# A change to a kernel

A Trainium2 kernel in raw Bass. Each change is traced through the code before it is run; then its result is given, and at the end why.

## The inputs

From the reference program:

~~~python
D_MODEL = 1024
BATCH = 1
SEQ = 256
DEPTH = 1
GRID_W = 64
CTX_LEN = 256
D_MIX = D_MODEL
D_FOURIER = D_MIX // 4
FOURIER_GROUPS = 4
D_FG = D_FOURIER // FOURIER_GROUPS
HEAD_DIM = 64
NA_HEADS = (D_MIX // 2) // HEAD_DIM
D_NA = NA_HEADS * HEAD_DIM
D_CONV = D_MIX - D_FOURIER - D_NA
CONV_WIDTH = 3
D_IN_PROJ = D_FOURIER + 3 * D_NA + 3 * D_CONV
NA_KH = 8
NA_KW = 16
NA_QB = 16
NA_KB = 32
N_GROUPS = 4
EXPERTS_PER_GROUP = 8
N_EXPERTS = N_GROUPS * EXPERTS_PER_GROUP
TOP_K = 2
D_EXPERT = 512
EPS = 1e-6
NEG_INF = -1e30
DEPTH_2 = 4
N_HEADS = D_MODEL // HEAD_DIM
SWA_KV_HEADS = max(1, N_HEADS // 8)
N_MIXERS = 3
SB_BLOCK = 128
MOBA_BLOCK = 256
MOBA_TOPK = 3
MOBA_QCHUNK = 16
SWA_WINDOW = 128
ROPE_THETA = 10000.0
D_FF = -(-8 * D_MODEL // (3 * 256)) * 256
_drawn_inputs = setup_inputs
def setup_inputs(seed=0):
    out = dict(first_inputs(seed))
    for name, value in second_inputs(seed + 1).items():
        if name != "x":
            out[name + "_2"] = value
    return out
def setup_inputs(seed=0):
    import zlib
    import numpy as np
    out = dict(_drawn_inputs(seed))
    spreads = {}
    factors = {'norm2': 2.68,
     'rpb': 8.0,
     'b_rg': 8.0,
     'b_re': 5.396,
     'norm_gain_2': 4.065,
     'moba_qk_gain_2': 8.0,
     'swa_qk_gain_2': 8.0,
     'swa_sinks_2': 200.0}
    for name, (base, spread) in spreads.items():
        noise = np.random.default_rng([zlib.crc32(name.encode()), seed]).standard_normal(out[name].shape)
        drawn = base * np.exp(spread * noise) if base else spread * noise
        out[name] = __import__('jax').numpy.asarray(drawn.astype(out[name].dtype))
    for name, factor in factors.items():
        out[name] = (out[name] * factor).astype(out[name].dtype)
    return out
~~~

## The kernel

This version passes the check below. Parts that the changes do not touch are left out, as marked.

~~~python
from contextlib import ExitStack
import numpy as np
import concourse.bass as bass
from concourse import mybir
F32 = mybir.dt.float32
F32R = mybir.dt.float32r
ALU = mybir.AluOpType
ACT = mybir.ActivationFunctionType
AX = mybir.AxisListType
P = 128
D = 1024
KT = D // P
T = 256
TT = T // P
HD = 64
SCALE = HD ** -0.5
# ... lines 17 to 21 left out
PAIRS = D // (2 * HD)
# ... lines 23 to 30 left out
RING = 3
SLOT = 4096
TRI = 3 * P
LAYERS = 4
CAP = 32
PACK = 2
# ... lines 37 to 43 stand in the diff
    CONST[_name] = (_at, _at + _n)
    _at += _n
N_CONST = _at
N_FIRST = CONST["headones"][0]
VEC = {}
_at = 0
for _name, _n in (("c", KT * 2), ("c2", KT), ("norm1", KT), ("norm2", KT), ("normf", KT), ("w_conv", 2 * 3),
                  ("b_ada", MODS), ("gains2", LAYERS * 2 * KT), ("b_ada2", LAYERS * MODS), ("qk_moba", 2),
                  ("qk_swa", 2), ("sinks", 8 * PAIRS), ("b_route", G + E)):
# ... lines 53 to 62 left out
FIRST = {}
_at = 0
for _name, _n, _ in PHASES:
    FIRST[_name] = _at
    _at += _n
def build(nc, ins, out, subs=2 + 2 * LAYERS):
# ... lines 69 to 71 left out
    with ctx:
        offset = {}
# ... lines 74 to 78 left out
        def sem(name):
            return ctx.enter_context(nc.semaphore(name))
        const = sb("const_sb", [P, N_CONST])
# ... lines 82 to 90 left out
        mixT = sb("mixT", [P, KT, T])
        work = sb("work", [P, 3, 4 * 2 * T])
# ... lines 93 to 101 left out
        vv = sb("vv", [P, 4, P])
        stat = sb("stat", [P, 8, 4])
# ... lines 104 to 112 left out
        bank = [ctx.enter_context(nc.psum_tensor(f"bank{i}", [P, 512], F32)) for i in range(8)]
# ... lines 114 to 119 stand in the diff
        flat = lambda t: t[:, :, :].rearrange("p k t -> p (k t)")
        parts = (0, 7, 14, 18, FT)
        def split_views(ring, xsq, xn, hT, mixT, work, qk, qn, qr, vv):
            v = {"xsq": xsq, "hT": hT}
            v["whi"] = [(mixT if f < 2 else xn)[:, 4 * (f % 2):4 * (f % 2) + 4, :].rearrange("p a (b n) -> p (a b) n", n=P) for f in range(4)]
# ... lines 125 to 129 left out
            v["w_gu"] = lambda n, f: ring[n % RING][:, :].rearrange("p (k n) -> p k n", k=KT)[:, :, f * P:(f + 1) * P]
            v["w_down"] = lambda n, f: ring[n % RING][:, parts[f] * P:parts[f + 1] * P]
            return v
        full = split_views(ring, xsq, xn, hT, mixT, work, qk, qn, qr, vv)
        part = split_views([as_parts(f"ring{s}", [P, SLOT]) for s in range(RING)],
# ... lines 135 to 140 stand in the diff
        pick = flat(mixT)[:, 0:TT * PACK * CAP].rearrange("p (t n) -> p t n", t=TT)
        spread = flat(mixT)[:, T:2 * T].rearrange("p (t n) -> p t n", t=TT)
        spreadT = flat(mixT)[:, 2 * T:3 * T]
        ye = flat(mixT)[:, 3 * T:4 * T]
# ... lines 145 to 150 left out
        bias = b16.rearrange("p (q h) n -> p q h n", q=TT)
        def cst(name, lo=0, n=None):
            a, b = CONST[name]
            return const[:, a + lo:(a + lo + n) if n else b]
# ... lines 155 to 157 left out
        landed = [sem(f"landed{s}") for s in range(RING)]
        used = [sem(f"used{s}") for s in range(RING)]
        loaded, const_loaded, rest_loaded, ctx_loaded, x_loaded, bias_loaded, side_loaded, head_loaded, head_used = (
            sem(n) for n in ("loaded", "const_loaded", "rest_loaded", "ctx_loaded", "x_loaded", "bias_loaded", "side_loaded", "head_loaded", "head_used"))
        ada_landed = [sem(f"ada_landed{s}") for s in range(3)]
# ... lines 163 to 165 left out
        sq_ready, ssq_done, ln_ms, rinv_ready, xn_ready, h_ready = (
            sem(n) for n in ("sq_ready", "ssq_done", "ln_ms", "rinv_ready", "xn_ready", "h_ready"))
        y_done, x_done = sem("y_done"), sem("x_done")
        bias_masked = sem("bias_masked")
        mix_proj, mix_act, mix_dve, dft_pe, dft_act = (sem(n) for n in ("mix_proj", "mix_act", "mix_dve", "dft_pe", "dft_act"))
        na = {n: sem("na_" + n) for n in (
            "qk_proj", "qk_ready", "v_ready", "scores", "s_ready", "mx", "m_ready", "e_ready", "rs", "p_ready",
            "t_done", "pt_act", "pt_dve", "o_done", "o_ready", "ada_row", "ada_done", "ada_ready")}
        sk = {n: sem("sb_" + n) for n in (
            "qk_proj", "qk_ready", "v_ready", "scores", "zm_ready", "abs", "exp", "ln", "sp_ready", "suffix",
            "w_ready", "a_ready", "o_done", "o_ready")}
        sf = {n: sem("sf_" + n) for n in (
# ... lines 178 to 180 left out
        sw = {n: sem("sw_" + n) for n in ("k_proj", "squared", "sin_ready", "k_ready")}
        route_done, route_act, route_step, hot_ready, top_ready, sel_ready, ranked, win_ready = (
            sem(n) for n in ("route_done", "route_act", "route_step", "hot_ready", "top_ready", "sel_ready", "ranked", "win_ready"))
        tok_turned, tok_act, tok_dve, zeroed, y_sum = (sem(n) for n in ("tok_turned", "tok_act", "tok_dve", "zeroed", "y_sum"))
        comb_turned, comb_ready, comb_sel, comb_bc, moe_gu, moe_silu, moe_mul, moe_hid = (
            sem(n) for n in ("comb_turned", "comb_ready", "comb_sel", "comb_bc", "moe_gu", "moe_silu", "moe_mul", "moe_hid"))
# ... lines 187 to 192 stand in the diff
        stored = sem("stored")
# ... lines 194 to 198 left out
        def wait_chunk(eng, n, r=0):
            eng.wait_ge(landed[n % RING], 16 * (n // RING + 1) + 16 * r)
        def wait_used(eng, n, r=0):
            eng.wait_ge(used[n % RING], n // RING + 1 + r)
# ... lines 203 to 214 left out
        def moe_branches(eng, expert, packed, before=None):
# ... lines 216 to 231 left out
        def group(j):
            return j * 2 // PAIRS
        GROUP = 3
        GROUPS = {"attn": ((6, 0), (6, T), (7, 0), (7, T)), "pairs": ((0, 0), (0, T), (2, 0), (2, T)),
                  "ffn": ((6, 0), (6, T), (7, 0), (7, T)), "down": ((4, 0), (4, T), (0, 0), (0, T)),
                  "norm2": ((1, 0), (1, T), (2, 0), (2, T)), "final": ((0, 0), (0, T), (1, 0), (1, T))}
        def group_bank(place, c):
            b, at = GROUPS[place][c]
# ... lines 240 to 294 left out
        def _(pe):
# ... lines 296 to 302 left out
            def project(dst, w, lo, h, ready=None):
                for k in range(KT):
                    if ready is not None:
                        pe.wait_ge(h_ready, ready + k + 1)
                    m = mm(dst, w[:, k, lo:lo + P], h[:, k, :], start=k == 0, stop=k == KT - 1)
                return m
# ... lines 309 to 313 left out
            def split_product(dst, w, x, start, stop):
                for a, b in ((0, 0), (0, 1), (1, 0)):
                    m = mm(dst, w[a], x[b], start=start and (a, b) == (0, 0), stop=stop and a == 1)
# ... lines 317 to 333 stand in the diff
                n = FIRST["out_0"] + d // 4
                if d % 4 == 0 and k0 == 0:
                    wait_chunk(pe, n)
                b, at = MIX_TILES[d]
                for k in MIX_ORDER[k0:k1]:
# ... lines 339 to 345 stand in the diff
                           start=i == 0, stop=i == len(tiles) - 1, skip_group_check=True)
                return m
            def tri(kt):
                return ((0, T), (0, T)) if kt == 0 else ((P, T), (T, TRI))
# ... lines 350 to 356 left out
            def ada(n, dst, r=0):
                wait_chunk(pe, n, r)
                four_tiles(dst, c_wide, chunk3(n, 512)).then_inc(used[n % RING], 1)
# ... lines 360 to 448 left out
                            m = nc.tensor.transpose(bank[4 + c][:, kt * P:(kt + 1) * P], prob[:, c, kt * P:(kt + 1) * P], cst("ident"))
# ... lines 450 to 488 left out
            if subs > 1:
# ... lines 490 to 495 left out
                        m = nc.tensor.transpose(bank[4 + 2 * t + k // 4][:, k % 4 * P:(k % 4 + 1) * P], hT[:, k, t * P:(t + 1) * P], cst("ident"))
# ... lines 497 to 499 left out
                sel = [rt[:, 2, t, :] for t in range(TT)]
# ... lines 501 to 549 left out
                            m = nc.tensor.transpose(bank[3][:, t * P:(t + 1) * P], spread[:, t, :], cst("ident"))
# ... lines 551 to 554 left out
                        nc.tensor.transpose(bank[2][:, 0:P], he, cst("ident")).then_inc(e_turned, 1)
# ... lines 556 to 568 left out
                def expert(e):
# ... lines 570 to 573 left out
                    for f in range(FT_E):
                        if f == 3:
                            pe.wait_ge(moe_hid, 4 * e + 1)
                        for half in range(2):
                            for k in range(KT):
                                at = f * T + half * P
# ... lines 580 to 594 left out
                        m = nc.tensor.transpose(bank[0][0:E, t * P:(t + 1) * P], comb[:, t, :], cst("ident"))
# ... lines 596 to 601 left out
            for i in layers:
# ... lines 603 to 608 left out
                def sb_pair(step, r, first=False, last=False):
                    j = step + RING * r + base
                    n = n0 + step
                    if not last:
                        wait_chunk(pe, n, r)
                        w = chunk3(n, 3 * P)
                        project(bank[0][:, 0:T], w, 0, hT, x0 if first else None)
                        project(bank[0][:, T:2 * T], w, P, hT).then_inc(sk["qk_proj"], 1)
                    if last:
                        group_rows(4 * i + 3, "pairs")
# ... lines 619 to 625 stand in the diff
                        m.then_inc(sk["suffix"], 1)
                    if not last:
                        pe.wait_ge(sk["v_ready"], j)
                        rows(bank[1][:, 0:T].rearrange("p (t n) -> p t n", t=TT), w, 2 * P, P, hT).then_inc(used[n % RING], 1)
                    if not first:
# ... lines 631 to 637 stand in the diff
                        for h in range(2):
                            hp = slice(64 * h, 64 * h + 64)
                            mm(bank[4 + h][:, 0:T], qk[hp, T:T + P], qk[hp, 0:T], start=True, stop=True)
                            m = mm(bank[4 + h][:, T:TRI], qk[hp, T + P:2 * T], qk[hp, P:T], start=True, stop=True)
                        m.then_inc(sk["scores"], 1)
                def sf_pair(step, r, first=False, last=False):
# ... lines 644 to 658 left out
                    if not last:
                        project(bank[0][:, T:2 * T], w, P, hT).then_inc(sf["qk_proj"], 1)
# ... lines 661 to 665 left out
                        rows(v2, w, 2 * P, P, hT, 1, 2).then_inc(used[n % RING], 1)
                    if not first:
# ... lines 668 to 674 stand in the diff
                        mm(bank[2][:, :], cst("rot"), qn[:, :], start=True, stop=True).then_inc(sf["rot"], 1)
                    if not first:
                        pe.wait_ge(sf["v_ready"], j)
# ... lines 678 to 684 stand in the diff
                    wait_chunk(pe, n)
                    w = chunk3(n, 3 * P)
                    project(bank[0][:, 0:T], w, 0, hT, x0)
                    project(bank[0][:, T:2 * T], w, P, hT).then_inc(sw["k_proj"], 1)
                    rows(bank[1][:, 0:T].rearrange("p (t n) -> p t n", t=TT), w, 2 * P, P, hT).then_inc(used[n % RING], 1)
                    pe.wait_ge(sw["squared"], 1)
                    mm(bank[2][:, :], cst("headones"), xsq[:, 0:2, :], start=True, stop=True).then_inc(sf["ssum"], 1)
                def swa_query(j, k0, k1):
# ... lines 693 to 698 left out
                    if k1 == KT:
                        m.then_inc(used[n % RING] if j % 4 == 3 else sf["qk_proj"], 1)
# ... lines 701 to 706 left out
                def swa_scores(j):
                    pe.wait_ge(sf["qr_ready"], base + j + 1)
                    for h in range(2):
                        hp = slice(64 * h, 64 * h + 64)
                        mm(bank[4 + h][:, 0:P], qr[hp, 0:P], kr[hp, group(j), 0:P], start=True, stop=True)
                        m = mm(bank[4 + h][:, P:TRI], qr[hp, P:T], kr[hp, group(j), :], start=True, stop=True)
                    m.then_inc(sf["scores"], 1)
                def swa_turn(j):
# ... lines 715 to 721 stand in the diff
                    pe.wait_ge(sf["pt_dve"], base + j + 1)
                    if j > 0:
                        pe.wait_ge(sf["o_ready"], base + j)
# ... lines 725 to 731 stand in the diff
                    swa_keys()
# ... lines 733 to 741 left out
                    for j in range(1, PAIRS + 2):
# ... lines 743 to 754 left out
                        if j < PAIRS:
                            swa_square_sum(j)
                        if j >= 2:
# ... lines 758 to 764 stand in the diff
                    group_columns(4 * i + 2, "attn")
# ... lines 766 to 773 stand in the diff
                if i + 1 in layers:
                    group_rows(4 * i + 4, "ffn")
                n0 = FIRST[f"gu_{i}"]
                def gate_up(step, r):
# ... lines 778 to 781 left out
                    for f in range(4):
# ... lines 783 to 789 left out
                        m.then_inc(tile_done if f < 3 else used[n % RING], 1)
# ... lines 791 to 800 left out
                def down(step, r):
# ... lines 802 to 805 left out
                    for f in range(4):
                        pe.wait_ge(w_lo, 4 * split_count(i, step, True) + f + 1 + 4 * RING * r)
                        for k in range(parts[f], parts[f + 1]):
                            if step == 0:
                                pe.wait_ge(f_lo, GU * i + k // 2 + 1)
                            at = (k - parts[f]) * P
# ... lines 812 to 820 left out
        def _(act):
            A = nc.scalar.activation
            def copy(o, i):
                return nc.scalar.copy(o, i)
# ... lines 825 to 911 left out
            if subs > 1:
# ... lines 913 to 924 left out
                def pack(p, first=False, last=False):
                    for h in range(PACK):
# ... lines 927 to 930 left out
                        copy(spreadT, bank[3][:, 0:T]).then_inc(spread_taken, 1)
                        wait_used(act, n0 + 2, e)
                        copy(ye, bank[2][:, T:2 * T]).then_inc(y_taken, 1)
                def expert(e):
                    for f in range(FT_E):
# ... lines 936 to 939 left out
                        A(gact[f % 3][:, 0, :], bank[f % 3][:, 0:T], ACT.Silu).then_inc(moe_silu, 1)
# ... lines 941 to 944 left out
            for i in layers:
# ... lines 946 to 949 left out
                act.wait_ge(mods_ready, 3 + 2 * i)
# ... lines 951 to 974 stand in the diff
                        act.wait_ge(sf["m_ready"], j)
                        for h in range(2):
# ... lines 977 to 986 stand in the diff
                        copy(qk[:, :], bank[0][:, :]).then_inc(sf["raw"], 1)
                        A(xsq[:, 0:2, :], b2, ACT.Square).then_inc(sf["raw"], 1)
                        act.wait_ge(sf["ssum"], j + 1)
                        A(xn[:, 0:2, :], bank[2][:, :].rearrange("p (t n) -> p t n", t=2), ACT.Ln, scale=1.0 / HD,
                          bias=cst("eps")).then_inc(sf["ln"], 1)
                        act.wait_ge(sf["ln"], j + 1)
# ... lines 993 to 1001 stand in the diff
                    act.wait_ge(sf["ln"], base + n)
                    A(dst, dst_ln, ACT.Exp, scale=-0.5).then_inc(sf["rinv"], 1)
                def swa_raw(j):
                    if j % 4 == 3:
                        wait_used(act, FIRST["qs"] + j // 4)
                    else:
                        act.wait_ge(sf["qk_proj"], base + j - j // 4 + 1)
                    copy(qk[:, j % 2 * T:(j % 2 + 1) * T], bank[j % 2][:, 0:T])
                    A(xsq[:, 0, :], bank[j % 2][:, 0:T], ACT.Square).then_inc(sw["squared"], 1)
                def swa_exp(j):
                    act.wait_ge(sf["m_ready"], base + j + 1)
# ... lines 1013 to 1019 stand in the diff
                    act.wait_ge(sw["k_proj"], 1)
                    copy(k_raw, bank[0][:, :])
                    A(xsq[:, 0:2, :], pair_of(bank[0]), ACT.Square).then_inc(sw["squared"], 1)
                    swa_inverse(1, pair_of(bank[2]), xn[:, 0:2, :], xn[:, 2:4, :])
                    swa_raw(0)
                    swa_inverse(2, bank[2][:, 0:T], xn[:, 0, :], xn[:, 2, :])
# ... lines 1026 to 1041 stand in the diff
                    pair = sb_pair if KINDS[i] == "sb" else sf_pair
                    pair(0, 0, first=True)
# ... lines 1044 to 1049 stand in the diff
                n0 = FIRST[f"gu_{i}"]
                n1 = FIRST[f"down_{i}"]
                def split(step, r, f, down=False):
# ... lines 1053 to 1057 left out
                    copy((part["whd"] if down else part["whi"])[f], (full["w_down"] if down else full["w_gu"])(n, f)).then_inc(w_hi, 1)
                def silu(step, r):
                    s = step % RING
                    wait_used(act, n0 + step, r)
                    A(gact[s][:, :, :], bank[2 * s][:, :].rearrange("p (t n) -> p t n", t=2), ACT.Silu).then_inc(ffn_silu, 1)
# ... lines 1063 to 1107 left out
        def _(dve):
# ... lines 1109 to 1184 left out
                    V.tensor_reduce(stat[:, 0, :], soft[:, :, :], AX.X, ALU.max).then_inc(na["mx"], 1)
# ... lines 1186 to 1223 left out
            def take_mods(g, place):
# ... lines 1225 to 1229 left out
                if part_of % 2:
                    dve.wait_ge(mods_taken, g + 1)
                    half = part_of // 2
                    at = 3 * KT * half + KT
                    V.scalar_tensor_tensor(gain[:, 2 * half, :], mod[:, at:at + KT], 1.0, vc("gains2", (2 * i + half) * KT, KT),
                                           ALU.add, ALU.mult).then_inc(mods_ready, 1)
            if subs > 1:
# ... lines 1237 to 1319 left out
                def expert(e):
                    V.tensor_scalar(comb_e[:, :], combT[:, :], const[0:E, bass.ds(CONST["ident"][0] + e, 1)], None,
                                    ALU.mult).then_inc(comb_sel, 1)
                    for f in range(FT_E):
# ... lines 1324 to 1326 left out
                        if f == 0:
                            dve.wait_ge(comb_bc, e + 1)
                            wait_used(dve, FIRST["moe"] + 2 - RING, e)
                        V.tensor_tensor(hid[:, f, :], gact[f % 3][:, 1, :], bank[3][:, 0:T], ALU.mult).then_inc(moe_hid, 1)
                moe_branches(dve, expert, packed, take_comb)
                wait_used(dve, FIRST["moe"] + 3 * E - 1)
                for d in range(KT):
                    V.scalar_tensor_tensor(xT[:, d, :], bank[4 + d // 2][:, (d % 2) * T:(d % 2 + 1) * T],
                                           mod[:, 5 * KT + d:5 * KT + d + 1], xT[:, d, :], ALU.mult, ALU.add).then_inc(x_done, 1)
                normalise(3)
                take_mods(1, "final")
            for i in layers:
# ... lines 1339 to 1344 stand in the diff
                    wait_used(dve, n0 + step, r)
                    V.tensor_copy(vv[:, 0:2, :], bank[1][:, 0:T].rearrange("p (t n) -> p t n", t=TT)).then_inc(k["v_ready"], 1)
                def sb_pair(step, r, first=False, last=False):
                    j = step + RING * r + base
                    mask = cst("mask_sb")
# ... lines 1350 to 1366 stand in the diff
                    mask = cst("mask_" + kind)
# ... lines 1368 to 1378 stand in the diff
                        V.tensor_tensor(stat[:, 0, :], stat[:, 6, :], snk, ALU.max).then_inc(sf["rs"], 1)
                        dve.wait_ge(sf["rs"], 3 * j - 2)
                        V.tensor_scalar(stat[:, 1, :], stat[:, 0, :], -1.0, None, ALU.mult).then_inc(sf["m_ready"], 1)
                        V.tensor_tensor(stat[:, 4, :], snk, stat[:, 0, :], ALU.subtract).then_inc(sf["sink_in"], 1)
                        dve.wait_ge(sf["e_ready"], j)
                        V.tensor_tensor(stat[:, 7, :], stat[:, 2, :], stat[:, 5, :], ALU.add).then_inc(sf["rs"], 1)
                        dve.wait_ge(sf["rs"], 3 * j - 1)
# ... lines 1386 to 1394 stand in the diff
                            V.scalar_tensor_tensor(qn[:, c * T:(c + 1) * T], qk[:, c * T:(c + 1) * T], vc("qk_" + kind, c, 1),
                                                   xn[:, 2 + c, :], ALU.mult, ALU.mult).then_inc(sf["qn_ready"], 1)
                        dve.wait_ge(sf["qn_ready"], 2 * j + 2)
                        V.tensor_tensor(xn[:, 4:6, :], qn[:, :].rearrange("p (c n) -> p c n", c=2),
# ... lines 1399 to 1405 stand in the diff
                                        cst("sin").unsqueeze(1).broadcast_to([P, 2, T]), ALU.mult).then_inc(sf["rope"], 1)
                        dve.wait_ge(sf["rope"], 2 * j + 2)
# ... lines 1408 to 1413 stand in the diff
                                           ALU.mult, ALU.mult).then_inc(sf["qn_ready"], 1)
                    dve.wait_ge(sf["qn_ready"], 2 * base + j + 2)
                    V.tensor_tensor(xn[:, 4, :], qn[:, 0:T], cst("cos"), ALU.mult).then_inc(sf["rope"], 1)
                def swa_turned(j):
# ... lines 1418 to 1421 left out
                    V.tensor_tensor(qr[:, 0:T], xn[:, 4, :], xn[:, 6, :], ALU.add).then_inc(sf["qr_ready"], 1)
# ... lines 1423 to 1433 stand in the diff
                    V.tensor_scalar(stat[:, 1, :], stat[:, 0, :], -1.0, None, ALU.mult).then_inc(sf["m_ready"], 1)
                    V.tensor_tensor(stat[:, 4, :], vc("sinks", 4 * j, 4), stat[:, 0, :], ALU.subtract).then_inc(sf["sink_in"], 1)
                def swa_scale(j):
                    dve.wait_ge(sf["e_ready"], base + j + 1)
                    V.tensor_tensor(stat[:, 7, :], stat[:, 2, :], stat[:, 5, :], ALU.add).then_inc(sf["rs"], 1)
                    dve.wait_ge(sf["rs"], 3 * base + 3 * j + 2)
# ... lines 1440 to 1447 stand in the diff
                    for g in range(2):
# ... lines 1449 to 1454 left out
                    wait_used(dve, FIRST["kv"])
                    V.tensor_copy(vv[:, 0:2, :], bank[1][:, 0:T].rearrange("p (t n) -> p t n", t=TT)).then_inc(sf["v_ready"], 1)
# ... lines 1457 to 1461 left out
                    V.tensor_tensor(kr[:, :, :], xn[:, 4:6, :], xn[:, 6:8, :], ALU.add).then_inc(sw["k_ready"], 1)
# ... lines 1463 to 1465 left out
                    for j in range(1, PAIRS + 2):
# ... lines 1467 to 1479 stand in the diff
                    pair = sb_pair if KINDS[i] == "sb" else sf_pair
                    pair(0, 0, first=True)
                    take_mods(4 * i + 2, "attn")
                    steps(dve, 1, PAIRS, pair)
                    pair(PAIRS, 0, last=True)
# ... lines 1485 to 1490 stand in the diff
                    break
                def split(step, r, f, down=False):
                    dve.wait_ge(w_hi, 4 * split_count(i, step, down) + f + 1 + 4 * RING * r)
                    n = FIRST[f"down_{i}" if down else f"gu_{i}"] + step
# ... lines 1495 to 1497 left out
                        m = V.tensor_tensor(part["w_gu"](n, f), full["w_gu"](n, f), part["whi"][f].bitcast(F32), ALU.subtract)
# ... lines 1499 to 1549 left out
def constants():
    i, t = np.arange(P), np.arange(T)
    col = {}
# ... lines 1553 to 1568 left out
    sb = [k < q, k + P < q[:, P:]]
# ... lines 1570 to 1577 left out
    dft = np.stack([np.cos(w), np.sin(w)], 1).reshape(TT, P, 2, T)
# ... lines 1579 to 1582 left out
    col["cd"] = np.where(same, np.cos(w) * norm, 0.0)
    col["sd"] = np.where(same, -np.sin(w) * norm, 0.0)
    col["iota"] = np.broadcast_to(np.arange(P) % CAP, (P, P))
    col["before"] = i[:, None] < i[None, :]
# ... lines 1587 to 1592 stand in the diff
    return out
def cols(v):
# ... lines 1595 to 1664 left out
~~~

## The check

Each version is built for the chip and then run in the instruction-level simulator with its race detector on. The run must end, and the outputs must be finite and agree with the reference within bounds. A version can fail by a data race, a semaphore race, a deadlock, NaN or inf, wrong values, a read of memory that it has not written, or a refusal by the build. The simulator fills memory that was never written with NaN and refuses most reads of bytes that still belong to an earlier tile.

## Change 1, to the kernel above

~~~diff
--- before.py
+++ after.py
@@ -37,7 +37,7 @@
 KINDS = ("sb", "moba", "swa", "sb")
 CONST = {}
 _at = 0
-for _name, _n in (("ident", P), ("ones", P), ("sel", 4), ("eps", 1), ("zero", 1),
+for _name, _n in (("ident", P), ("ones", P), ("sel", 4), ("eps", 1), ("zero", 1), ("spare", 2),
                   ("headones", P), ("rot", P), ("suffix", P), ("cos", T), ("sin", T),
                   ("mask_sb", TRI), ("mask_moba", TRI), ("mask_swa", TRI), ("mask_na", T),
                   ("dft", TT * 2 * T), ("cd", P), ("sd", P), ("iota", P), ("before", P)):
@@ -114,6 +114,9 @@
         soft = work[:, 0, :].rearrange("p (c n) -> p c n", c=4)
         prob = work[:, 1, :].rearrange("p (c n) -> p c n", c=4)
         probT = work[:, 2, :].rearrange("p (h n) -> p h n", h=2)
+        soft_l = work[:, :, :].rearrange("p k t -> p (k t)")[:, 0:4 * TRI].rearrange("p (c n) -> p c n", c=4)
+        prob_l = work[:, :, :].rearrange("p k t -> p (k t)")[:, 4 * TRI:8 * TRI].rearrange("p (c n) -> p c n", c=4)
+        probT_l = work[:, :, :].rearrange("p k t -> p (k t)")[:, 8 * TRI:10 * TRI].rearrange("p (c n) -> p c n", c=2)
         rt = work[:, 0, 0:12 * TT * E].rearrange("p (i t e) -> p i t e", i=12, t=TT)
         lnms = xn[:, KT - 1, :]
         rinv2 = [qn[:, 0:T], rinv[:, :]]
@@ -135,6 +138,12 @@
                            *(as_parts(n, [P, KT, T]) for n in ("xsq", "xn", "hT", "mixT")), as_parts("work", [P, 3, 4 * 2 * T]),
                            *(as_parts(n, [P, 2 * T]) for n in ("qk", "qn", "qr")), as_parts("vv", [P, 4, P]))
         hid = full["hid"]
+        mix_hi = nc.alloc_sbuf_tensor_at("mix_hi", [P, KT, T], F32R, offset=offset["work"] + 4 * 4096)
+        mix_hi32 = nc.alloc_sbuf_tensor_at("mix_hi32", [P, KT, T], F32, offset=offset["work"] + 4 * 4096)
+        mix_lo = nc.alloc_sbuf_tensor_at("mix_lo", [P, KT, T], F32R, offset=offset["mixT"])
+        w_out_hi = [nc.alloc_sbuf_tensor_at("w_out_hi0", [P, KT, P], F32R, offset=offset["const_sb"] + 4 * CONST["dft"][0]),
+                    nc.alloc_sbuf_tensor_at("w_out_hi1", [P, KT, P], F32R, offset=offset["gact0"])]
+        w_out_hi = [t[:, :, :] for t in w_out_hi] + part["whi"][2:4]
         htok = flat(xn).rearrange("p (t d) -> p t d", t=TT)
         pos = logit[:, :, 0:E]
         xg = flat(xsq)[:, 0:KT * PACK * CAP].rearrange("p (k n) -> p k n", k=KT)
@@ -187,6 +196,7 @@
         picked, gathered, x_packed, spread_ready, spread_turned, spread_taken, e_silu, e_hidden, e_turned, e_taken, y_taken, y_spread = (
             sem(n) for n in ("picked", "gathered", "x_packed", "spread_ready", "spread_turned", "spread_taken", "e_silu", "e_hidden",
                              "e_turned", "e_taken", "y_taken", "y_spread"))
+        out_hi, out_lo, o_low = (sem(n) for n in ("out_hi", "out_lo", "o_low"))
         w_hi, w_lo, h_hi, h_lo, f_hi, f_lo, tile_done = (
             sem(n) for n in ("w_hi", "w_lo", "h_hi", "h_lo", "f_hi", "f_lo", "tile_done"))
         ffn_silu, ffn_hid = sem("ffn_silu"), sem("ffn_hid")
@@ -317,17 +327,22 @@
                 return m
             def chunk3(n, cols):
                 return slot(n)[:, 0:KT * cols].rearrange("p (k n) -> p k n", k=KT)
-            def out_proj(name, g=None):
+            def out_proj(i):
+                g = 4 * i + 3
                 for c in range(2):
-                    n = FIRST[name] + c
-                    wait_chunk(pe, n)
-                    w = chunk3(n, 512)
-                    if c == 1 and g is not None:
+                    n = FIRST[f"out_{i + 1}"] + c
+                    if c == 1:
                         group_columns(g, "pairs")
                     for f in range(4):
-                        if (c, f) == (1, 2) and g is not None:
+                        if (c, f) == (1, 2):
                             pe.wait_ge(mods_taken, g + 1)
-                        project(bank[(4 + 4 * c + f) % 8][:, 0:T], w, f * P, mixT).then_inc(y_done if f < 3 else used[n % RING], 1)
+                        pe.wait_ge(out_lo, 8 * i + 4 * c + f + 1)
+                        for k in range(KT):
+                            if (c, f, k) == (0, 0, KT - 1):
+                                pe.wait_ge(o_low, PAIRS * (i + 1))
+                            m = split_product(bank[(4 + 4 * c + f) % 8][:, 0:T], (w_out_hi[f][:, k, :], part["w_gu"](n, f)[:, k, :]),
+                                              (mix_hi[:, k, :], mix_lo[:, k, :]), k == 0, k == KT - 1)
+                        m.then_inc(y_done if f < 3 else used[n % RING], 1)
             MIX_TILES = ((0, 0), (0, T), (2, 0), (2, T), (1, 0), (1, T), (6, 0), (7, 0))
             MIX_ORDER = (0, 1, 6, 7, 2, 3, 4, 5)
             def mix_out(d, k0, k1):
@@ -339,7 +354,7 @@
                     m = mm(bank[b][:, at:at + T], chunk3(n, 512)[:, k, d % 4 * P:(d % 4 + 1) * P], mixT[:, k, :],
                            start=k == MIX_ORDER[0] and at == 0, stop=k == MIX_ORDER[-1], skip_group_check=True)
                 return m
-            def values(o, h, tiles, cols):
+            def values(o, h, tiles, cols, probT=probT):
                 for i, kt in enumerate(tiles):
                     (a, b), (c, d) = cols(kt)
                     m = mm(o[64 * h:64 * h + 64, a:b], vv[:, kt, 64 * h:64 * h + 64], probT[:, h, c:d],
@@ -619,7 +634,7 @@
                     if not first:
                         pe.wait_ge(sk["sp_ready"], j)
                         for h in range(2):
-                            sp_ = soft[:, 2 + h, :]
+                            sp_ = soft_l[:, 2 + h, :]
                             mm(bank[6 + h][:, 0:T], cst("suffix"), sp_[:, 0:T], start=True, stop=False, skip_group_check=True)
                             mm(bank[6 + h][:, P:T], cst("ones"), sp_[:, T:TRI], start=False, stop=True, skip_group_check=True)
                             m = mm(bank[6 + h][:, T:TRI], cst("suffix"), sp_[:, T:TRI], start=True, stop=True, skip_group_check=True)
@@ -631,7 +646,7 @@
                         pe.wait_ge(sk["v_ready"], j)
                         pe.wait_ge(sk["a_ready"], j)
                         for h in range(2):
-                            m = values(bank[3], h, range(TT), tri)
+                            m = values(bank[3], h, range(TT), tri, probT_l)
                         m.then_inc(sk["o_done"], 1)
                     if not last:
                         pe.wait_ge(sk["qk_ready"], j + 1)
@@ -668,7 +683,7 @@
                         pe.wait_ge(sf["p_ready"], j)
                         for h in range(2):
                             for c in range(3):
-                                m = nc.tensor.transpose(bank[6 + h][:, c * P:(c + 1) * P], prob[:, h, c * P:(c + 1) * P], cst("ident"))
+                                m = nc.tensor.transpose(bank[6 + h][:, c * P:(c + 1) * P], prob_l[:, h, c * P:(c + 1) * P], cst("ident"))
                         m.then_inc(sf["t_done"], 1)
                     if not last:
                         pe.wait_ge(sf["qn_ready"], 2 * j + 2)
@@ -678,7 +693,7 @@
                         pe.wait_ge(sf["pt_act"], j)
                         pe.wait_ge(sf["pt_dve"], j)
                         for h in range(2):
-                            m = values(bank[3], h, range(TT), tri)
+                            m = values(bank[3], h, range(TT), tri, probT_l)
                         m.then_inc(sf["o_done"], 1)
                 def swa_keys():
                     n = FIRST["kv"]
@@ -715,7 +730,7 @@
                     pe.wait_ge(sf["p_ready"], base + j + 1)
                     for h in range(2):
                         for c in range(3):
-                            m = nc.tensor.transpose(bank[6 + h][:, c * P:(c + 1) * P], prob[:, h, c * P:(c + 1) * P], cst("ident"))
+                            m = nc.tensor.transpose(bank[6 + h][:, c * P:(c + 1) * P], prob_l[:, h, c * P:(c + 1) * P], cst("ident"))
                     m.then_inc(sf["t_done"], 1)
                 def swa_values(j):
                     pe.wait_ge(sf["pt_act"], base + j + 1)
@@ -725,7 +740,7 @@
                     for h in range(2):
                         for kt in range(TT):
                             (a, b), (c, d) = tri(kt)
-                            m = mm(bank[3][64 * h:64 * h + 64, a:b], vv[:, kt, 64 * group(j):64 * group(j) + 64], probT[:, h, c:d],
+                            m = mm(bank[3][64 * h:64 * h + 64, a:b], vv[:, kt, 64 * group(j):64 * group(j) + 64], probT_l[:, h, c:d],
                                    start=kt == 0, stop=kt == TT - 1, skip_group_check=True)
                     m.then_inc(sf["o_done"], 1)
                 def swa():
@@ -758,7 +773,7 @@
                             swa_values(j - 2)
                 if KINDS[i] == "swa":
                     swa()
-                    pe.wait_ge(sf["o_ready"], base + PAIRS)
+                    pe.wait_ge(o_low, PAIRS * (i + 1) - 1)
                 else:
                     pair = sb_pair if KINDS[i] == "sb" else sf_pair
                     pair(0, 0, first=True)
@@ -766,8 +781,8 @@
                     pe.wait_ge(mods_taken, 4 * i + 3)
                     steps(pe, 1, PAIRS, pair)
                     pair(PAIRS, 0, last=True)
-                    pe.wait_ge((sk if KINDS[i] == "sb" else sf)["o_ready"], base + PAIRS)
-                out_proj(f"out_{i + 1}", 4 * i + 3)
+                    pe.wait_ge(o_low, PAIRS * (i + 1) - 1)
+                out_proj(i)
                 if 3 + 2 * i >= subs:
                     break
                 norm(5 + 2 * i)
@@ -951,24 +966,36 @@
                 norm(4 + 2 * i, xT, ready, hT, gcol(0), scol(mod, 0))
                 group_out(4 * i + 2, "attn")
                 base = epoch(i)
+                def cast_out(c, f):
+                    n = FIRST[f"out_{i + 1}"] + c
+                    if f == 0:
+                        wait_chunk(act, n)
+                    copy(w_out_hi[f], full["w_gu"](n, f)).then_inc(out_hi, 1)
                 def sb_pair(step, r, first=False, last=False):
                     j = step + RING * r + base
-                    lne = prob[:, 0:2, 0:TRI]
+                    lne = prob_l[:, 0:2, 0:TRI]
                     if not first:
                         act.wait_ge(sk["zm_ready"], j)
-                        A(lne, soft[:, 0:2, 0:TRI], ACT.Abs).then_inc(sk["abs"], 1)
+                        A(lne, soft_l[:, 0:2, 0:TRI], ACT.Abs).then_inc(sk["abs"], 1)
                         act.wait_ge(sk["abs"], j)
                         A(lne, lne, ACT.Exp, scale=-1.0).then_inc(sk["exp"], 1)
                         act.wait_ge(sk["exp"], j)
                         A(lne, lne, ACT.Ln, bias=1.0).then_inc(sk["ln"], 1)
+                    if last:
+                        cast_out(0, 0)
                     if not last:
                         act.wait_ge(sk["qk_proj"], j + 1)
                         copy(qk[:, :], bank[0][:, :]).then_inc(sk["qk_ready"], 1)
                     if not first:
                         act.wait_ge(sk["w_ready"], j)
-                        A(probT[:, :, 0:TRI], prob[:, 2:4, 0:TRI], ACT.Exp).then_inc(sk["a_ready"], 1)
+                        A(probT_l[:, :, 0:TRI], prob_l[:, 2:4, 0:TRI], ACT.Exp).then_inc(sk["a_ready"], 1)
+                        if last:
+                            cast_out(0, 1)
                         act.wait_ge(sk["o_done"], j)
-                        copy(mixT[:, j - 1 - base, :], bank[3][:, 0:T]).then_inc(sk["o_ready"], 1)
+                        copy(mix_hi[:, j - 1 - base, :], bank[3][:, 0:T]).then_inc(sk["o_ready"], 1)
+                    if last:
+                        cast_out(0, 2)
+                        cast_out(0, 3)
                 def sf_pair(step, r, first=False, last=False):
                     j = step + RING * r + base
                     if not first:
@@ -977,10 +1004,12 @@
                             for q in range(2):
                                 cols = slice(0, P) if q == 0 else slice(P, TRI)
                                 c = 2 * h + q
-                                A(prob[:, h, cols], soft[:, h, cols], ACT.Exp, bias=stat[:, 1, c:c + 1],
+                                A(prob_l[:, h, cols], soft_l[:, h, cols], ACT.Exp, bias=stat[:, 1, c:c + 1],
                                   accum_out=stat[:, 2, c:c + 1])
                         act.wait_ge(sf["sink_in"], j)
                         A(stat[:, 5, :], stat[:, 4, :], ACT.Exp).then_inc(sf["e_ready"], 1)
+                        if last:
+                            cast_out(0, 0)
                     if not last:
                         act.wait_ge(sf["qk_proj"], j + 1)
                         b2 = bank[0][:, :].rearrange("p (t n) -> p t n", t=2)
@@ -993,9 +1022,14 @@
                         A(xn[:, 2:4, :], xn[:, 0:2, :], ACT.Exp, scale=-0.5).then_inc(sf["rinv"], 1)
                     if not first:
                         act.wait_ge(sf["t_done"], j)
-                        copy(probT[:, 0, 0:TRI], bank[6][:, 0:TRI]).then_inc(sf["pt_act"], 1)
+                        copy(probT_l[:, 0, 0:TRI], bank[6][:, 0:TRI]).then_inc(sf["pt_act"], 1)
+                        if last:
+                            cast_out(0, 1)
                         act.wait_ge(sf["o_done"], j)
-                        copy(mixT[:, j - 1 - base, :], bank[3][:, 0:T]).then_inc(sf["o_ready"], 1)
+                        copy(mix_hi[:, j - 1 - base, :], bank[3][:, 0:T]).then_inc(sf["o_ready"], 1)
+                    if last:
+                        cast_out(0, 2)
+                        cast_out(0, 3)
                 def swa_inverse(n, cols, dst_ln, dst):
                     act.wait_ge(sf["ssum"], base + n)
                     A(dst_ln, cols, ACT.Ln, scale=1.0 / HD, bias=cst("eps")).then_inc(sf["ln"], 1)
@@ -1013,7 +1047,7 @@
                     for h in range(2):
                         for q, cols in enumerate((slice(0, P), slice(P, TRI))):
                             c = 2 * h + q
-                            A(prob[:, h, cols], soft[:, h, cols], ACT.Exp, bias=stat[:, 1, c:c + 1], accum_out=stat[:, 2, c:c + 1])
+                            A(prob_l[:, h, cols], soft_l[:, h, cols], ACT.Exp, bias=stat[:, 1, c:c + 1], accum_out=stat[:, 2, c:c + 1])
                     act.wait_ge(sf["sink_in"], base + j + 1)
                     A(stat[:, 5, :], stat[:, 4, :], ACT.Exp).then_inc(sf["e_ready"], 1)
                 def swa():
@@ -1026,16 +1060,22 @@
                     for j in range(1, PAIRS + 2):
                         if j < PAIRS:
                             swa_raw(j)
+                        if j == PAIRS + 1:
+                            cast_out(0, 0)
                         if j >= 2:
                             act.wait_ge(sf["t_done"], base + j - 1)
-                            copy(probT[:, 0, 0:TRI], bank[6][:, 0:TRI]).then_inc(sf["pt_act"], 1)
+                            copy(probT_l[:, 0, 0:TRI], bank[6][:, 0:TRI]).then_inc(sf["pt_act"], 1)
+                        if j == PAIRS + 1:
+                            cast_out(0, 1)
                         if j < PAIRS:
                             swa_inverse(j + 2, bank[2][:, 0:T], xn[:, 0, :], xn[:, 2, :])
                         if j >= 2:
                             act.wait_ge(sf["o_done"], base + j - 1)
-                            copy(mixT[:, j - 2, :], bank[3][:, 0:T]).then_inc(sf["o_ready"], 1)
+                            copy(mix_hi[:, j - 2, :], bank[3][:, 0:T]).then_inc(sf["o_ready"], 1)
                         if j <= PAIRS:
                             swa_exp(j - 1)
+                    cast_out(0, 2)
+                    cast_out(0, 3)
                 if KINDS[i] == "swa":
                     swa()
                 else:
@@ -1044,6 +1084,12 @@
                     steps(act, 1, PAIRS, pair)
                     pair(PAIRS, 0, last=True)
                 group_out(4 * i + 3, "pairs")
+                for f in range(4):
+                    if f < 3:
+                        act.wait_ge(y_done, 3 + 6 * i + f + 1)
+                    else:
+                        wait_used(act, FIRST[f"out_{i + 1}"])
+                    cast_out(1, f)
                 if 3 + 2 * i >= subs:
                     break
                 act.wait_ge(mods_ready, 4 + 2 * i)
@@ -1339,6 +1385,14 @@
                 normalise(4 + 2 * i)
                 n0 = FIRST.get(f"pair_{i}")
                 base = epoch(i)
+                def low_out(c, f):
+                    n = FIRST[f"out_{i + 1}"] + c
+                    dve.wait_ge(out_hi, 8 * i + 4 * c + f + 1)
+                    V.tensor_tensor(part["w_gu"](n, f), full["w_gu"](n, f), w_out_hi[f][:, :, :].bitcast(F32),
+                                    ALU.subtract).then_inc(out_lo, 1)
+                def low_mix(k, j, at):
+                    dve.wait_ge(k["o_ready"], j)
+                    V.tensor_tensor(mix_lo[:, at, :], bank[3][:, 0:T], mix_hi32[:, at, :], ALU.subtract).then_inc(o_low, 1)
                 def values(k, step, r, j, first):
                     if not first:
                         dve.wait_ge(k["o_done"], j)
@@ -1350,17 +1404,26 @@
                     if not first:
                         dve.wait_ge(sk["scores"], j)
                         for h in range(2):
-                            m = V.scalar_tensor_tensor(soft[:, h, 0:TRI], bank[4 + h][:, 0:TRI], SCALE, mask, ALU.mult, ALU.add)
+                            m = V.scalar_tensor_tensor(soft_l[:, h, 0:TRI], bank[4 + h][:, 0:TRI], SCALE, mask, ALU.mult, ALU.add)
                         m.then_inc(sk["zm_ready"], 1)
                         dve.wait_ge(sk["ln"], j)
-                        V.scalar_tensor_tensor(soft[:, 2:4, 0:TRI], soft[:, 0:2, 0:TRI], 0.0, prob[:, 0:2, 0:TRI],
+                        V.scalar_tensor_tensor(soft_l[:, 2:4, 0:TRI], soft_l[:, 0:2, 0:TRI], 0.0, prob_l[:, 0:2, 0:TRI],
                                                ALU.max, ALU.add).then_inc(sk["sp_ready"], 1)
+                        if last:
+                            low_out(0, 0)
                         dve.wait_ge(sk["suffix"], j)
                         for h in range(2):
-                            m = V.tensor_tensor(prob[:, 2 + h, 0:TRI], soft[:, h, 0:TRI], bank[6 + h][:, 0:TRI], ALU.subtract)
+                            m = V.tensor_tensor(prob_l[:, 2 + h, 0:TRI], soft_l[:, h, 0:TRI], bank[6 + h][:, 0:TRI], ALU.subtract)
                         m.then_inc(sk["w_ready"], 1)
+                        if last:
+                            low_out(0, 1)
                     if not last:
                         values(sk, step, r, j, first)
+                    if not first:
+                        low_mix(sk, j, j - 1 - base)
+                    if last:
+                        low_out(0, 2)
+                        low_out(0, 3)
                 def sf_pair(step, r, first=False, last=False):
                     j = step + RING * r + base
                     kind = KINDS[i]
@@ -1368,11 +1431,11 @@
                     if not first:
                         dve.wait_ge(sf["scores"], j)
                         for h in range(2):
-                            m = V.scalar_tensor_tensor(soft[:, h, 0:TRI], bank[4 + h][:, 0:TRI], SCALE, mask, ALU.mult, ALU.add)
+                            m = V.scalar_tensor_tensor(soft_l[:, h, 0:TRI], bank[4 + h][:, 0:TRI], SCALE, mask, ALU.mult, ALU.add)
                         m.then_inc(sf["s_ready"], 1)
                         dve.wait_ge(sf["s_ready"], j)
-                        V.tensor_reduce(stat[:, 6, 0:4:2], soft[:, 0:2, 0:P], AX.X, ALU.max)
-                        V.tensor_reduce(stat[:, 6, 1:4:2], soft[:, 0:2, P:TRI], AX.X, ALU.max).then_inc(sf["mx"], 1)
+                        V.tensor_reduce(stat[:, 6, 0:4:2], soft_l[:, 0:2, 0:P], AX.X, ALU.max)
+                        V.tensor_reduce(stat[:, 6, 1:4:2], soft_l[:, 0:2, P:TRI], AX.X, ALU.max).then_inc(sf["mx"], 1)
                         dve.wait_ge(sf["mx"], j)
                         sink = (j - 1 - base) * 4
                         snk = vec[:, bass.ds(VEC["sinks"][0] + 4 * PAIRS * (kind == "moba") + sink, 4)]
@@ -1386,9 +1449,11 @@
                         V.reciprocal(stat[:, 3, :], stat[:, 7, :]).then_inc(sf["rs"], 1)
                         dve.wait_ge(sf["rs"], 3 * j)
                         for h in range(2):
-                            V.tensor_scalar(prob[:, h, 0:P], prob[:, h, 0:P], stat[:, 3, 2 * h:2 * h + 1], None, ALU.mult)
-                            m = V.tensor_scalar(prob[:, h, P:TRI], prob[:, h, P:TRI], stat[:, 3, 2 * h + 1:2 * h + 2], None, ALU.mult)
+                            V.tensor_scalar(prob_l[:, h, 0:P], prob_l[:, h, 0:P], stat[:, 3, 2 * h:2 * h + 1], None, ALU.mult)
+                            m = V.tensor_scalar(prob_l[:, h, P:TRI], prob_l[:, h, P:TRI], stat[:, 3, 2 * h + 1:2 * h + 2], None, ALU.mult)
                         m.then_inc(sf["p_ready"], 1)
+                    if last:
+                        low_out(0, 0)
                     if not last:
                         dve.wait_ge(sf["rinv"], j + 1)
                         for c in range(2):
@@ -1399,7 +1464,7 @@
                                         cst("cos").unsqueeze(1).broadcast_to([P, 2, T]), ALU.mult).then_inc(sf["rope"], 1)
                     if not first:
                         dve.wait_ge(sf["t_done"], j)
-                        V.tensor_copy(probT[:, 1, 0:TRI], bank[7][:, 0:TRI]).then_inc(sf["pt_dve"], 1)
+                        V.tensor_copy(probT_l[:, 1, 0:TRI], bank[7][:, 0:TRI]).then_inc(sf["pt_dve"], 1)
                     if not last:
                         dve.wait_ge(sf["rot"], j + 1)
                         V.tensor_tensor(xn[:, 6:8, :], bank[2][:, :].rearrange("p (c n) -> p c n", c=2),
@@ -1408,6 +1473,13 @@
                         V.tensor_tensor(qr[:, :].rearrange("p (c n) -> p c n", c=2), xn[:, 4:6, :], xn[:, 6:8, :],
                                         ALU.add).then_inc(sf["qr_ready"], 1)
                         values(sf, step, r, j, first)
+                    if last:
+                        low_out(0, 1)
+                    if not first:
+                        low_mix(sf, j, j - 1 - base)
+                    if last:
+                        low_out(0, 2)
+                        low_out(0, 3)
                 def swa_normed(j):
                     dve.wait_ge(sf["rinv"], base + j + 2)
                     V.scalar_tensor_tensor(qn[:, 0:T], qk[:, j % 2 * T:(j % 2 + 1) * T], vc("qk_swa", 0, 1), xn[:, 2, :],
@@ -1423,11 +1495,11 @@
                 def swa_maxima(j):
                     dve.wait_ge(sf["scores"], base + j + 1)
                     for h in range(2):
-                        m = V.scalar_tensor_tensor(soft[:, h, 0:TRI], bank[4 + h][:, 0:TRI], SCALE, cst("mask_swa"), ALU.mult, ALU.add)
+                        m = V.scalar_tensor_tensor(soft_l[:, h, 0:TRI], bank[4 + h][:, 0:TRI], SCALE, cst("mask_swa"), ALU.mult, ALU.add)
                     m.then_inc(sf["s_ready"], 1)
                     dve.wait_ge(sf["s_ready"], base + j + 1)
-                    V.tensor_reduce(stat[:, 6, 0:4:2], soft[:, 0:2, 0:P], AX.X, ALU.max)
-                    V.tensor_reduce(stat[:, 6, 1:4:2], soft[:, 0:2, P:TRI], AX.X, ALU.max).then_inc(sf["mx"], 1)
+                    V.tensor_reduce(stat[:, 6, 0:4:2], soft_l[:, 0:2, 0:P], AX.X, ALU.max)
+                    V.tensor_reduce(stat[:, 6, 1:4:2], soft_l[:, 0:2, P:TRI], AX.X, ALU.max).then_inc(sf["mx"], 1)
                     dve.wait_ge(sf["mx"], base + j + 1)
                     V.tensor_tensor(stat[:, 0, :], stat[:, 6, :], vc("sinks", 4 * j, 4), ALU.max).then_inc(sf["rs"], 1)
                     dve.wait_ge(sf["rs"], 3 * base + 3 * j + 1)
@@ -1440,8 +1512,8 @@
                     V.reciprocal(stat[:, 3, :], stat[:, 7, :]).then_inc(sf["rs"], 1)
                     dve.wait_ge(sf["rs"], 3 * base + 3 * j + 3)
                     for h in range(2):
-                        V.tensor_scalar(prob[:, h, 0:P], prob[:, h, 0:P], stat[:, 3, 2 * h:2 * h + 1], None, ALU.mult)
-                        m = V.tensor_scalar(prob[:, h, P:TRI], prob[:, h, P:TRI], stat[:, 3, 2 * h + 1:2 * h + 2], None, ALU.mult)
+                        V.tensor_scalar(prob_l[:, h, 0:P], prob_l[:, h, 0:P], stat[:, 3, 2 * h:2 * h + 1], None, ALU.mult)
+                        m = V.tensor_scalar(prob_l[:, h, P:TRI], prob_l[:, h, P:TRI], stat[:, 3, 2 * h + 1:2 * h + 2], None, ALU.mult)
                     m.then_inc(sf["p_ready"], 1)
                 def swa():
                     dve.wait_ge(sf["rinv"], base + 1)
@@ -1467,13 +1539,21 @@
                         if j <= PAIRS:
                             swa_turned(j - 1)
                             swa_maxima(j - 1)
+                        if j >= 3:
+                            low_mix(sf, base + j - 2, j - 3)
+                        if j == PAIRS + 1:
+                            low_out(0, 0)
                         if j >= 2:
                             dve.wait_ge(sf["t_done"], base + j - 1)
-                            V.tensor_copy(probT[:, 1, 0:TRI], bank[7][:, 0:TRI]).then_inc(sf["pt_dve"], 1)
+                            V.tensor_copy(probT_l[:, 1, 0:TRI], bank[7][:, 0:TRI]).then_inc(sf["pt_dve"], 1)
                         if j < PAIRS:
                             swa_normed(j)
                         if j <= PAIRS:
                             swa_scale(j - 1)
+                    low_out(0, 1)
+                    low_mix(sf, base + PAIRS, PAIRS - 1)
+                    low_out(0, 2)
+                    low_out(0, 3)
                 if KINDS[i] == "swa":
                     swa()
                 else:
@@ -1485,6 +1565,8 @@
                 for c in range(2):
                     for f in range(4):
                         update(c, f, FIRST[f"out_{i + 1}"] + c, 1 + i, 2)
+                        if c == 0:
+                            low_out(1, f)
                     if c == 0:
                         take_mods(4 * i + 3, "pairs")
                 if 3 + 2 * i >= subs:
@@ -1587,6 +1669,7 @@
     col["sel"] = np.stack([(i % 64 == 32 * h + which) for h in range(2) for which in range(2)], 1)
     col["eps"] = np.full((P, 1), EPS)
     col["zero"] = np.zeros((P, 1))
+    col["spare"] = np.zeros((P, 2))
     out = np.zeros((P, N_CONST), np.float32)
     for name, (a, b) in CONST.items():
         out[:, a:b] = col[name]
~~~

### Trace

**Step 1. The diff, in order.**
- `CONST` gains `("spare", 2)`, and `col["spare"]` gets zeros at the end.
- `soft_l`, `prob_l` and `probT_l` are dense views of `work` with stride TRI.
- `mix_hi`/`mix_hi32` alias `work` at byte 16384. `mix_lo` aliases `mixT`. `w_out_hi` has four homes: the `dft` constant, `gact0`, and `part["whi"][2:4]` (in `xn`).
- Three semaphores are new: `out_hi`, `out_lo`, `o_low`.
- PE: `out_proj(i)` does split products. `values` takes a `probT` argument. Attention reads the `_l` views. The waits before `out_proj` become `o_low`.
- ACT: `cast_out` is added, attention output goes to `mix_hi`, and second-chunk casts follow `group_out`.
- DVE: `low_out` and `low_mix` are added in sb, sf, swa and between the updates.

**Step 2. Does everything in `work` fit?**
`work` holds 3·2048 = 6144 words per partition. `soft_l` is 0..1536, `prob_l` 1536..3072, `probT_l` 3072..3840. `mix_hi` starts at 16384/4 = 4096 and takes 8·256 = 2048 words, ending at 6144. These are disjoint and in bounds. With c up to 3, sb's `soft_l[:, 2:4, 0:TRI]` ends at 1536. Every sb, sf and swa use printed in the diff is switched together, on all three engines. NA keeps the old views and runs before the layers.

**Step 3. Do the constants stay sound?**
Before `headones`: 128+128+4+1+1+2 = 264 words. `dft` starts at 264 + 384 + 512 + 1152 + 256 = 2568, byte 10272, a multiple of 32. It has TT·2·T = 1024 words, and `w_out_hi0` needs KT·P = 1024, so `cd` is untouched. `N_FIRST` moves with `headones`, and the host fills by name, so the layout agrees. `dft` is overwritten first at the end of layer 0's attention. The Fourier mixer that uses it belongs to the first block, whose outputs feed layer 0.

`w_out_hi1` needs 4096 bytes from `gact0`. A `gact[s]` used as [P, 2, T] is 2048 bytes, so it reaches into what follows, presumably `gact1`. The allocation lines are left out.

**Step 4. The `bank[3]` reuse with a second reader.**
ACT copies `bank[3]` into `mix_hi` and increments `o_ready`. DVE then waits `k["o_ready"], j` and reads `bank[3]`, so the two readers do not collide. Can PE overwrite it first?
- sb, pair j=2: PE waits `a_ready` 2, which needs `w_ready` 2, issued on DVE after `low_mix` of pair 1. VectorE is strict FIFO, and `w_ready` fires on its own completion. Closed for a middle trip as well.
- sf: PE waits `pt_dve` j+1, and DVE performs `low_mix` j before that copy.
- swa: at loop j=3 DVE runs `low_mix(sf, base+1, 0)`, then the `pt_dve` copy that reaches base+2. PE's `swa_values(1)` waits for base+2. At j=9, `low_mix(base+7, 6)` precedes `pt_dve` base+8, the value `swa_values(7)` waits for. The last, `low_mix(base+8, 7)`, comes after the loop.

**Step 5. Could the new waits close a cycle in swa?**
At j=3 DVE waits `o_ready` base+1. ACT gives it in its loop 2, after `o_done` base+1 from `swa_values(0)`, which needs `pt_dve` base+1 from DVE loop 2. ACT's copy precedes `swa_exp(1)`, whose own waits are met by DVE's `swa_maxima(1)` in loop 2. No cycle. At j=9 ACT casts before `t_done`, and DVE's `low_out(0, 0)` needs `out_hi` 8i+1 only.

**Step 6. The last pair in sb and sf.**
In sb, ACT does Ln, cast (0,0), Exp `a_ready`, cast (0,1), copy, then casts 2 and 3. DVE does `sp_ready`, low (0,0), `w_ready`, low (0,1), `low_mix`, low 2, low 3. Each low needs only an ACT item whose inputs DVE has already issued. In sf, ACT's cast (0,0) follows `e_ready` and DVE's low (0,0) follows `p_ready`. DVE's low (0,1) follows `pt_dve`, and ACT's cast (0,1) follows `t_done`. Both drain.

`xn` is overwritten by cast (0,2), after the final `o_done`. The sf and swa DVE readers of `xn` finished before `qr_ready`, which precedes those scores. Closed by `act.wait_ge(sf["o_done"], j)`.

**Step 7. The weight path.**
ACT waits for the chunk, reads `full["w_gu"]`, and increments `out_hi`. DVE waits 8i+4c+f+1, subtracts in place, and increments `out_lo`. PE waits the same number. Layer 0 counts 1..8, layer 1 counts 9..16, so the totals match. PE's removed `wait_chunk` is covered through `out_lo`. The slot is released only by the f=3 matmul's `used`, after all four strips. Views `[P, 8, 128]` agree: `xn[:, 4a:4a+4]` regrouped gives 8×128.

PE also needs `mix_hi` and `mix_lo`. It waits `o_low` 8(i+1)-1 before the projection and 8(i+1) at k=7, each increment coming after `o_ready`. k=0..6 read only the first seven slices.

**Step 8. Is `y_done` counted right for the second casts?**
`act.wait_ge(y_done, 3 + 6 * i + f + 1)` assumes the first block gives 3 increments. Each `out_proj` gives six. The first block's increment lines are left out. `MIX_TILES` packs d=0..5 two per bank in banks 0, 2 and 1, then d=6 and 7 in banks 6 and 7. One signal per completed bank gives d=1, 3, 5, 6, 7. Those at d=3 and d=7 end a chunk and would go to `used`, leaving exactly 3. A count of 6 would make the wait stale and let ACT overwrite a strip PE is reading, but the bank layout supports 3.

**Step 9. Deadlock around mods.**
PE at (1,2) waits `mods_taken` g+1. DVE reaches `take_mods` after updates (0,0..3) and `low_out(1, 0..3)`. These need ACT's casts, the last waiting `used` of chunk 0, which PE gave before c=1. ACT's `group_out` comes before the casts and needs PE's group rows, issued in the last pair or swa. PE's (1,0) and (1,1) wait `out_lo` 8i+5 and 8i+6, supplied the same way. It drains.

**Step 10. Banks and operands.**
c=0 uses banks 4..7. DVE finished the last scores and suffix reads before the `w_ready` that leads to `a_ready` (sb) or the `pt_dve` (sf, swa) that PE waits for. c=1 uses banks 0..3, and `bank[3]`'s last reader is covered by `o_low` at k=7. `low_mix` has one PSUM input, and `low_out` has none. DVE and ACT write SBUF as F32R, and PE reads rounded hi and lo. `split_product` starts at k=0 on (0,0) and stops at k=7 with a=1. Numerically it adds hi·hi, hi·lo and lo·hi, dropping only lo·lo.

**Step 11. Aliases not visible.**
`k_raw` and `kr` are defined in omitted lines. If `kr` lay in the formerly unused part of `work`, the dense views could hit it. No printed line says so.

**Step 12. Weighing.**
No printed line yields a failure. The riskiest new access is ACT's rewrite of `w_out_hi[f]` for c=1, closed by the `y_done` wait if the base is 3, which the bank packing bears out. Next is DVE's late read of `bank[3]`, closed by `w_ready`/`pt_dve` order. The forecast is a pass, with a data race as the residual risk.

Verdict before the run: it passes the check (chance of passing: 83 in 100).

### Result

The version read memory that it had not written, or went out of bounds.

~~~text
RuntimeError: Attempt to read data for sbuf tensor mix_hi32_62 (id: 57) accessed memory that's potentially conflicting with
  - mix_hi_61 (line 141, 
~~~

## Trying a fix

The message refuses a read through `mix_hi32` of bytes that conflict with `mix_hi`; its text is cut after the first conflicting tensor. Both are separate allocations at `offset["work"] + 4 * 4096`. ACT writes each slice through `mix_hi` with `copy(mix_hi[:, j - 1 - base, :], ...)` and increments `o_ready`. DVE waits for that in `low_mix` and reads `mix_hi32[:, at, :]`, a tensor that nothing writes. The order and the offset are right; the owner of the bytes is not the tensor read. The line that set it off is the second allocation, `mix_hi32`. The repair has to give an F32 reading of the tensor that was written, as `split` and `low_out` do with `.bitcast(F32)`. Changing the definition serves all layer kinds through `low_mix`. The printed uses of `mix_lo` and `w_out_hi` write and read through one tensor each, so they need no change.

~~~diff
--- before.py
+++ after.py
@@ -140,5 +140,5 @@
         hid = full["hid"]
         mix_hi = nc.alloc_sbuf_tensor_at("mix_hi", [P, KT, T], F32R, offset=offset["work"] + 4 * 4096)
-        mix_hi32 = nc.alloc_sbuf_tensor_at("mix_hi32", [P, KT, T], F32, offset=offset["work"] + 4 * 4096)
+        mix_hi32 = mix_hi[:, :, :].bitcast(F32)
         mix_lo = nc.alloc_sbuf_tensor_at("mix_lo", [P, KT, T], F32R, offset=offset["mixT"])
         w_out_hi = [nc.alloc_sbuf_tensor_at("w_out_hi0", [P, KT, P], F32R, offset=offset["const_sb"] + 4 * CONST["dft"][0]),
~~~

`low_mix` now reads the tensor that ACT wrote, with the same bytes, indices and element size, so the refusal should go. No wait, count or space total changes. Indexing the bitcast view with a loop value is a small new risk. The first fault may have hidden others at the end of layer 0: the 4096 bytes at `gact0`, whose neighbours are not printed, and the base 3 in the `y_done` wait. These keep the forecast below certainty. Chance of passing: 80 in 100.

The patched version passed the check.

The run confirms that `low_mix` may read the bytes through a view of `mix_hi`, and that indexing this view works in the layer loops. With the patch, the forecast's worries, the room at `gact0` and the base 3, drew no refusal from the check. Reads, waits and bytes stay as they were: the patch only quiets the check, gives up nothing of the change, and was not run on a chip. The printed code shows no other place to mend.

## Why change 1 failed

The deciding rule comes from the check's text and the message: most reads under one tensor of bytes last written under another tensor placed over them are refused. Before the change these lines could not break it, because ACT wrote the attention output to `mixT` and PE read it as `mixT`.

Address, extent and bits are the same either way, and the `o_ready` wait already orders ACT's write before DVE's read. By that code a chip would read the intended data, so only the checker objects. No chip run shows this.

The trace in hindsight. Step 2's numbers are right: `mix_hi` "starts at 16384/4 = 4096 and takes 8·256 = 2048 words", and the regions it lists are disjoint. Its gap is that it never looked at `mix_hi32`, which Step 1 had named beside `mix_hi` as if the two were one buffer. Step 7 then cleared the `mix` operands through `o_ready` and `o_low`, and Step 10 checked dtype and bank but not the name. Nobody asked who writes `mix_hi32`, although three printed ACT copies name `mix_hi` and none names the other.

The false statement is Step 12's "No printed line yields a failure": the printed allocation of `mix_hi32` and its read in `low_mix` yield one in this check. Step 8's "Each `out_proj` gives six" `y_done` is right (three per chunk), and Step 6's claim that sf's DVE readers of `xn` finished before `qr_ready` holds. Step 8 inferred its 3 from bank packing rather than from printed increments; the patched version keeps that wait unchanged and passed, so no simulator fault lay there.

To carry over. When a change allocates a second tensor over bytes that another tensor holds, whatever the dtypes, check that the bytes were last written under the very tensor that is read; for most reads a wait and equal addresses do not satisfy this checker, while a `bitcast` of the written tensor does.
